# A change to a kernel

A Trainium2 kernel in Tile for eight cores. Each change is traced through the code before it is run; then its result is given, and at the end why.

## The inputs

From the reference program:

~~~python
D_MODEL = 1024
BATCH = 1
SEQ = 512
DEPTH = 2
CTX_LEN = 256
GRID_W = 64
RMS_EPS = 1e-6
D_FF = 4 * D_MODEL
RW_HEADS = 8
RW_HEAD_DIM = 64
RW_WIDTH = RW_HEADS * RW_HEAD_DIM
RW_DECAY_RANK = 64
RW_ICLR_RANK = 64
RW_GATE_RANK = 128
RW_VRES_RANK = 32
RW_GN_EPS = 64e-5
RW_SPLIT = (RW_WIDTH, 2 * RW_WIDTH, 3 * RW_WIDTH,
            3 * RW_WIDTH + RW_DECAY_RANK,
            3 * RW_WIDTH + 2 * RW_DECAY_RANK,
            3 * RW_WIDTH + 2 * RW_DECAY_RANK + RW_ICLR_RANK,
            3 * RW_WIDTH + 2 * RW_DECAY_RANK + 2 * RW_ICLR_RANK)
RW_COLS = 3 * RW_WIDTH + 2 * RW_DECAY_RANK + 2 * RW_ICLR_RANK + RW_GATE_RANK
GLA_HEADS = 4
GLA_DK = 64
GLA_DV = 128
GLA_KW = GLA_HEADS * GLA_DK
GLA_VW = GLA_HEADS * GLA_DV
GLA_QKV_W = 2 * GLA_KW + GLA_VW
GLA_GATE_RANK = 16
GLA_TAU = 16.0
GLA_CHUNK = 64
GLA_SPLIT = (GLA_QKV_W, GLA_QKV_W + GLA_GATE_RANK, GLA_QKV_W + 2 * GLA_GATE_RANK)
GLA_COLS = GLA_QKV_W + 2 * GLA_GATE_RANK + GLA_VW
~~~

The reference program's inputs, by name, type and shape, before any split over the cores:

~~~text
x: bfloat16 [1, 512, 1024]
c: bfloat16 [1, 1024]
ctx: bfloat16 [1, 256, 1024]
c_ctx: bfloat16 [1024]
w_in: bfloat16 [2, 1024, 5536]
rw_mu: bfloat16 [2, 1920]
rw_w0: bfloat16 [2, 2, 512]
rw_w_up: bfloat16 [2, 2, 64, 512]
rw_a0: bfloat16 [2, 2, 512]
rw_a_up: bfloat16 [2, 2, 64, 512]
rw_g_up: bfloat16 [2, 128, 512]
rw_k_k: bfloat16 [2, 512]
rw_k_a: bfloat16 [2, 512]
rw_r_k: bfloat16 [2, 8, 64]
rw_gn_w: bfloat16 [2, 512]
rw_gn_b: bfloat16 [2, 512]
rw_vres_down: bfloat16 [1, 512, 32]
rw_vres_up: bfloat16 [1, 32, 512]
rw_vres_bias: bfloat16 [1, 512]
rw_out: bfloat16 [2, 512, 1024]
gla_conv: bfloat16 [2, 3, 1024]
gla_alpha_up: bfloat16 [2, 2, 16, 256]
gla_alpha_bias: bfloat16 [2, 2, 256]
gla_norm_w: bfloat16 [2, 128]
gla_out: bfloat16 [2, 512, 1024]
merge_out: bfloat16 [2, 1024, 1024]
mlp_w1: bfloat16 [2, 1024, 4096]
mlp_w2: bfloat16 [2, 4096, 1024]
ada_w: bfloat16 [2, 1024, 6144]
ada_b: bfloat16 [2, 6144]
norm_mix_pre: bfloat16 [2, 1024]
norm_mix_post: bfloat16 [2, 1024]
norm_ffn_pre: bfloat16 [2, 1024]
norm_ffn_post: bfloat16 [2, 1024]
~~~

## The kernel

This version passes the check below. Parts that the changes do not touch are left out, as marked.

~~~python
import math
import concourse.bass as bass
import concourse.tile as tile
from concourse import mybir
BF = mybir.dt.bfloat16
F32 = mybir.dt.float32
AF = mybir.ActivationFunctionType
OP = mybir.AluOpType
GROUPS = [list(range(8))]
EIGHT = ("core_a", "core_b", "hbm")
DBG = None
def input_shard_spec():
# ... lines 13 to 38 left out
HALF = (slice(0, 64), slice(64, 128))
LAT = slice(0, 512)
CTX = slice(512, 768)
# ... lines 42 to 44 left out
        self.kern, self.engine, self.ins = kern, engine, ins
# ... lines 46 to 53 left out
class Kern:
    def __init__(self, tc, ins, outs):
        self.tc, self.nc, self.ins, self.out = tc, tc.nc, ins, outs[0]
# ... lines 57 to 66 left out
    def p2(self):
        return self.pp.tile([128, 1024], F32, name="p2", tag="p2", bufs=2)
    def p1(self):
        return self.pp.tile([128, 512], F32, name="p1", tag="p1", bufs=4)
    def mm(self, out, lhsT, rhs, start=True, stop=True):
        return self.nc.tensor.matmul(out, lhsT, rhs, start=start, stop=stop)
    def warm(self, n, behind=None):
        ps = self.p1()
# ... lines 75 to 78 left out
    def act(self, out, in_, func=AF.Copy, **kw):
        i = self.nc.scalar.activation(out, in_, func, **kw)
        if func in (AF.Tanh, AF.Ln):
            assert (func == AF.Tanh) == (self.tset == 0)
            self.after(i, self.tload, False)
            self.tops.append(i)
        return i
    def after(self, a, b, sync=True):
        c = mybir.DependencyClass.Sync if sync else mybir.DependencyClass.NoSync
        self.tc.add_manual_dep(a.ins, b.ins.name, mybir.DependencyInfo(c, mybir.DependencyReason.DATA), reason="order")
# ... lines 89 to 99 left out
    def allgather(self, dst, src, pat):
        with self.tc.collective(replica_groups=GROUPS, shared_outs=[dst], sems=1) as cc:
            n = cc.remote_dma_broadcast_einops(dst, src, remote_sem=cc.sems[0], repeat=pat)
            cc.wait_inc(cc.sems[0], n, acquire=[dst])
    def alltoall(self, dst, src, pat):
        with self.tc.collective(replica_groups=GROUPS, shared_outs=[dst], sems=1) as cc:
            n = cc.remote_dma_broadcast_einops(dst, src, remote_sem=cc.sems[0], rearrange=pat)
            cc.wait_inc(cc.sems[0], n, acquire=[dst])
# ... lines 108 to 110 left out
        self.act(out, in_, AF.Ln, scale=scale, bias=b)
        self.tops.append(self.act(out, out, AF.Exp, scale=-0.5))
# ... lines 113 to 115 left out
    def consts(self):
        nc, cp = self.nc, self.cp
        g = nc.gpsimd
        ident = cp.tile([128, 128], F32, name="ident")
# ... lines 120 to 122 left out
        self.ident = ident
        self.idb = cp.tile([128, 128], BF, name="idb")
# ... lines 125 to 131 left out
    def consts_late(self):
        nc, cp = self.nc, self.cp
        g = nc.gpsimd
        ident = self.ident
# ... lines 136 to 173 left out
        self.fb = []
# ... lines 175 to 190 left out
        self.after(nc.vector.tensor_scalar(out=self.incg[:], in0=inc[:], scalar1=1.0 / 16, scalar2=None, op0=OP.mult), self.scins, False)
# ... lines 192 to 207 left out
        dv = nc.vector
        mDT = cp.tile([128, 64], BF, name="mDT")
        mMG = cp.tile([128, 128], BF, name="mMG")
        self.after(dv.scalar_tensor_tensor(out=mDT[:], in0=stx[:], scalar=-1.0, in1=m16[:], op0=OP.mult, op1=OP.mult), self.scins, False)
        self.after(dv.tensor_copy(out=mMG[:, 0:64], in_=stx[:]), self.scins, False)
        self.after(dv.tensor_copy(out=mMG[:, 64:128], in_=inc[:]), self.scins, False)
# ... lines 214 to 216 left out
        self.after(dv.tensor_tensor(out=mD[:], in0=stt[:], in1=m16[:], op=OP.mult), self.scins, False)
        self.after(dv.tensor_tensor(out=mL2[:], in0=stt[:], in1=m32[:], op=OP.mult), self.scins, False)
        self.after(dv.tensor_tensor(out=mL1[:], in0=mL2[:], in1=mD[:], op=OP.subtract), self.scins, False)
        self.after(dv.tensor_tensor(out=mL2[:], in0=stt[:], in1=mL2[:], op=OP.subtract), self.scins, False)
        self.mDT, self.mMG, self.mD, self.mL1, self.mL2 = mDT, mMG, mD, mL1, mL2
    def vecs_a(self):
        nc, ins = self.nc, self.ins
        cc = self.cp.tile([16, 128], BF, name="cc")
# ... lines 225 to 234 left out
        self.cc, self.vra, self.xr = cc, vr, xr
    def silu_c(self):
        nc = self.nc
        ps = self.pp.tile([128, 2048], BF, name="pt", tag="p2", bufs=2)
# ... lines 239 to 241 left out
        th = self.cp.tile([128, 2, 8], F32, name="cth")
# ... lines 243 to 254 left out
        nc, ins, pid = self.nc, self.ins, self.pid
# ... lines 256 to 280 left out
        ps2 = self.pp.tile([128, 2048], BF, name="pt", tag="p2", bufs=2)
# ... lines 282 to 287 left out
    def layer_consts(self, l, behind=None):
# ... lines 289 to 307 left out
        kks = self.sp.tile([128, 2, 64], BF, name="kks", tag="kks", bufs=2)
        v.tensor_scalar(out=kks[:], in0=self.selk[:], scalar1=vf[:, 12:13], scalar2=None, op0=OP.mult)
        self.kks = kks
# ... lines 311 to 315 left out
        nc, ins, pid = self.nc, self.ins, self.pid
# ... lines 317 to 344 left out
    def load_small(self, l):
        nc, ins = self.nc, self.ins
# ... lines 347 to 361 left out
        if l == 1:
            vd = self.wp.tile([128, 32], BF, name="wvd")
# ... lines 364 to 368 left out
    def load_tail(self, l, gate):
        nc, ins = self.nc, self.ins
# ... lines 371 to 374 left out
        wo = self.wp.tile([128, 8, 1024], BF, name="wo")
        wm = self.wp.tile([128, 8, 1024], BF, name="wm")
# ... lines 377 to 381 left out
        self.wo, self.wm, self.w1, self.w2 = wo, wm, w1, w2
# ... lines 383 to 389 left out
    def ada(self, l, behind=None):
        nc, aw = self.nc, self.aw
        mine = self.cp.tile([128, 6, 2], F32, name="mod_mine", tag="mod_mine%d" % l)
        ps = self.p1()
# ... lines 394 to 401 left out
        every = self.cp.tile([128, 8, 12], F32, name="mod_all", tag="mod_all%d" % l)
        self.allgather(every[:], mine[:].rearrange("p j a -> p (j a)"), "R p f -> S p R f")
        self.every = every
# ... lines 405 to 418 left out
    def modv(self, l, a, m, n):
        return self.mod[l][:, m, a, :].unsqueeze(2).broadcast_to([128, 8, n])
    def rstd(self, src, n, scale=1.0):
        nc = self.nc
        sq = self.sp.tile([128, 8, 96], BF, name="sq", tag="sq")
        self.act(sq[:, :, 0:n], src, AF.Square, scale=scale)
        ps = self.p1()
        for k in range(8):
            self.rins = self.mm(ps[:, 0:n], self.ones[:], sq[:, k, 0:n], start=k == 0, stop=k == 7)
        rs = self.sp.tile([128, 96], F32, name="rs", tag="rs", bufs=2)
        self.rsq(rs[:, 0:n], ps[:, 0:n], 1.0 / 1024, 0)
        return rs
    def parts(self, n):
        return [(0, slice(0, 64), self.nc.vector)] + ([(1, slice(64, 96), self.nc.gpsimd)] if n == 96 else [])
    def bcn(self, rs, s):
        return rs[:, s].unsqueeze(1).broadcast_to([128, 8, s.stop - s.start])
    def modulate(self, l, x, n, shift, gain, rs=None):
        t = self.sp.tile([128, 8, 96], F32, name="tm", tag=("Gs", "QR")[self.alt()])
        h = self.sp.tile([128, 8, 96], BF, name="hown", tag="hown")
        rs = rs or self.rstd(x[:, :, 0:n], n)
        for a, s, e in self.parts(n):
            e.tensor_tensor(out=t[:, :, s], in0=x[:, :, s], in1=self.modv(l, a, gain, s.stop - s.start), op=OP.mult)
        for a, s, e in self.parts(n):
            e.tensor_tensor(out=t[:, :, s], in0=t[:, :, s], in1=self.bcn(rs, s), op=OP.mult)
            i = e.tensor_tensor(out=h[:, :, s], in0=t[:, :, s], in1=self.modv(l, a, shift, s.stop - s.start), op=OP.add)
            if a == 0:
                self.hins = i
        return h
    def residual(self, l, x, m, n, gain, scale=1.0):
        nc = self.nc
        t = self.sp.tile([128, 8, 96], F32, name="tm", tag=("Gs", "QR")[self.alt()])
        rs = self.rstd(m, n, scale)
        for a, s, e in self.parts(n):
            nc.vector.scalar_tensor_tensor(out=t[:, :, s], in0=m[:, :, s], scalar=scale, in1=self.modv(l, a, gain, s.stop - s.start), op0=OP.mult, op1=OP.mult)
        for a, s, e in self.parts(n):
            e.tensor_tensor(out=t[:, :, s], in0=t[:, :, s], in1=self.bcn(rs, s), op=OP.mult)
            i = e.tensor_tensor(out=x[:, :, s], in0=x[:, :, s], in1=t[:, :, s], op=OP.add)
# ... lines 456 to 461 stand in the diff
        for j, c0 in enumerate((128, 256, 384, 768)):
            for k in range(8):
                self.lrins = self.mm(p3[:, j, 0:96], self.wproj[:, k, c0:c0 + 128], h[:, k, :], start=k == 0, stop=k == 7)
        lr = self.sp.tile([128, 4, 96], BF, name="lr", tag="rd")
        self.act(lr[:], p3[:, :, 0:96])
        stage = self.bp.tile([128, 8, 4, 96], BF, name="stage", tag="stage")
        self.allgather(stage[:], lr[:], "R p k f -> S p R k f")
        return stage
    def gather(self, h, n):
        ev = self.bp.tile([128, 2, 8, 4, 96], BF, name="every", tag="every", bufs=2)
        o = [ev[:, q] if n == 96 else ev[:, q, :, :, 0:n] for q in range(2)]
        with self.tc.collective(replica_groups=GROUPS, shared_outs=o, sems=2) as cc:
            w = [cc.remote_dma_broadcast_einops(o[q], h[:, 4 * q:4 * q + 4, 0:n], remote_sem=cc.sems[q], repeat="R p k f -> S p R k f") for q in range(2)]
            for q in range(2):
                cc.wait_inc(cc.sems[q], w[q], acquire=[o[q]])
# ... lines 477 to 479 left out
    def proj(self, ev, w, c0, m, k_tiles=8, ctx=True):
        ps = self.p2()
        for k in range(k_tiles):
            self.mm(ps[0:m, 0:512], w[:, k, c0:c0 + m], self.evk(ev, k, slice(0, 64)), start=k == 0, stop=k == k_tiles - 1)
        if ctx:
            for k in range(k_tiles):
                self.mm(ps[0:m, 512:768], w[:, k, c0:c0 + m], self.evk(ev, k, slice(64, 96)), start=k == 0, stop=k == k_tiles - 1)
# ... lines 487 to 493 left out
    def projmix(self, ev, c0, m, cols, fb, big=False):
        w = self.wproj
        if big:
            pl = self.p2()
            pc = pl[:, 512:1024]
        else:
            pl, pc = self.p1(), self.p1()
# ... lines 501 to 504 left out
        for rows, col in cols:
# ... lines 506 to 508 left out
    def mix(self, i, fb):
        ps = self.p2()
        for s, o in ((LAT, LO), (CTX, CO - 512)):
            for n, j in enumerate((1, 0, 2)):
                d = self.dg[:, i, 0 if (j == 2 and i < 4) else j, :]
                self.mm(ps[:, s], d, fb[:, s.start + o + j - 1:s.stop + o + j - 1], start=n == 0, stop=n == 2)
        return ps
    def alt(self):
        self.altn = getattr(self, "altn", 0) + 1
        return self.altn % 2
    def it(self, i, name, shape, dt):
        return self.sp.tile(shape, dt, name=name, tag="i%d" % i)
    def mm768(self, ps, lhsT, rhs, m=128, po=0):
# ... lines 522 to 528 left out
    def logits(self, f, up, bias):
        ps = self.p2()
        for s in (LAT, CTX):
            w = (s.stop - s.start) // 64
            for h in HALF:
                self.mm(ps[h, s].rearrange("p (c n) -> p c n", n=64), self.e0[h, :],
                        self.us[h, bias, :].unsqueeze(1).broadcast_to([64, w, 64]), True, False)
            for c in range(s.start // 64, s.stop // 64):
                for h in HALF:
                    self.mm(ps[h, 64 * c:64 * c + 64], f[h, 64 * c:64 * c + 64], self.us[h, up, :], False, 64 * c + 64 == s.stop)
        return ps
    def cums(self, lw, mask):
        ps = self.p2()
# ... lines 542 to 554 left out
    def layer(self, l, x, hown, ev, stage):
        nc, sp = self.nc, self.sp
        dv, po = nc.vector, nc.gpsimd
        rcol, gcol = (l == 1), (l == 0)
        full = slice(0, 128)
        A0, A1 = HALF
        n = 96 if l == 0 else 64
        pv = self.pv
        fb = self.fb
        def t768(name, tag=None, dt=BF):
            return sp.tile([128, 768], dt, name=name, tag=tag or name)
        def t12(name, tag=None, dt=BF):
            return sp.tile([128, 12, 64], dt, name=name, tag=tag or name)
        vv, f_wd, f_ad, f_rk = t768("vv"), t768("f_wd"), t768("f_ad"), t768("f_rk")
        f_gd, f_gqk, ald = t768("f_gd"), t768("f_gqk"), t768("ald")
        def silu(out, ps, rows):
            th = t768("th", dt=F32)
            self.act(th[rows, :], ps[rows, 0:768], AF.Tanh, scale=0.5)
            dv.scalar_tensor_tensor(out=out[rows, :], in0=th[rows, :], scalar=1.0, in1=ps[rows, 0:768], op0=OP.add, op1=OP.mult)
        def flip(dst, src, neg=False):
            ps = self.p2()
            self.quad(64, lambda h, c: (ps[h, 64 * c:64 * c + 64], src(h, c), self.idb[h, h]))
            self.act(dst, self.c3(ps[:, 0:768]), AF.Copy, scale=-1.0 if neg else 1.0)
# ... lines 578 to 585 left out
        def cat(t):
            return t[:].rearrange("p d c -> p (d c)")
        def sel(w, src):
            ps = self.p2()
            self.mm768(ps, w, src)
            return ps
        QR = sp.tile([128, 12, 2, 64], BF, name="QR")
        Kb, Bb = t12("Kb", "qs"), t12("Bb")
        kr, rd, rkp, kq, kk = t768("kr"), t768("rd"), t768("rkp"), t768("kq"), t768("kk")
        e1, e2, e3 = t768("e1"), t768("e2"), t768("e3")
        kf, ae, tha = t768("kf"), t768("ae"), t768("tha")
        lw = t12("lw")
        def pj(i, c0, f, ps, o, ks=range(8)):
            for k in ks:
                self.mm(ps[:, 0:o], self.wproj[:, k, c0:c0 + 128], self.evk(ev, k, f), start=k == 0, stop=k == 7)
        TL, TC = slice(0, 64), slice(64, 96)
        def lat_ev(i, ps, rows, col):
            return dv.tensor_copy(out=self.seqv(fb[i][rows, LO:LO + 512]), in_=self.perm(ps[rows, 0:512], col))
        def ctx_ev(i, ps):
            self.act(fb[i][:, CO:CO + 256], ps[:, 0:256])
        with self.tc.manual_schedule(engines={mybir.EngineType.PE, mybir.EngineType.Activation, mybir.EngineType.DVE}):
            pr, pc = self.p1(), self.p1()
            pj(0, 0, TL, pr, 512)
            gate = lat_ev(0, pr, full, rcol)
# ... lines 610 to 624 stand in the diff
                lat_ev(4, pl, rows, col)
            psq = sel(self.bdo[:], kq)
            kn = t768("kn", "GQ", F32)
            self.rsq(kn[:], psq[:, 0:768], 1.0, 1)
            self.table(0)
            p_wd = self.mix(1, fb[1])
            self.act(f_wd[:], p_wd[:, 0:768], AF.Tanh)
            p_ad = self.mix(2, fb[2])
            dv.tensor_copy(out=f_ad[:], in_=p_ad[:, 0:768])
            pq = self.p1()
            pj(5, 640, TL, pq, 512, range(0, 4))
            ps = self.logits(f_wd, 0, 2)
            thw = t768("thw", dt=F32)
            self.act(thw[:], ps[:, 0:768], AF.Tanh, scale=0.5)
            pj(5, 640, TL, pq, 512, range(4, 8))
            lat_ev(5, pq, full, gcol)
            ps = sel(self.up[:], f_ad)
            self.act(tha[:], ps[:, 0:768], AF.Tanh, scale=0.5, bias=pv[:, 1:2])
            dv.tensor_scalar(out=lw[:], in0=self.c3(thw[:]), scalar1=1.0, scalar2=-0.5 * math.exp(-0.5), op0=OP.add, op1=OP.mult)
            dv.tensor_scalar(out=ae[:], in0=tha[:], scalar1=0.5, scalar2=0.5, op0=OP.mult, op1=OP.add)
            dv.tensor_scalar(out=kf[:], in0=tha[:], scalar1=pv[:, 2:3], scalar2=pv[:, 3:4], op0=OP.mult, op1=OP.add)
            pk = sel(cat(self.kks), f_rk)
            dv.tensor_tensor(out=kk[:], in0=pk[:, 0:768], in1=kn[:], op=OP.mult)
            ps = self.cums(lw, self.inc)
            self.act(e3[:], ps[:, 0:768], AF.Exp, scale=-1.0)
            ps1 = self.cums(lw, self.stx)
            pq2 = self.p1()
            pj(5, 640, TC, pq2, 256)
            self.act(e1[:], ps1[:, 0:768], AF.Exp)
            self.act(e2[:], ps[:, 0:768], AF.Exp)
            ctx_ev(5, pq2)
            dv.tensor_tensor(out=ae[:], in0=ae[:], in1=e3[:], op=OP.mult)
            dv.tensor_tensor(out=Bb[:], in0=self.c3(kk[:]), in1=self.c3(ae[:]), op=OP.mult)
            dv.tensor_tensor(out=QR[:, :, 0, :], in0=self.c3(kk[:]), in1=self.c3(e1[:]), op=OP.mult)
            dv.tensor_tensor(out=QR[:, :, 1, :], in0=self.c3(rd[:]), in1=self.c3(e2[:]), op=OP.mult)
# ... lines 660 to 666 left out
        MG = sp.tile([128, 12, 128], BF, name="MG")
        X = t12("X", "lw")
        V = sp.tile([128, 12, 128], BF, name="V")
        ZQ = sp.tile([128, 12, 2, 64], BF, name="ZQ")
        Bt, Kt = t12("Bt"), t12("Kt")
        lg = t12("lg")
        ge2, ge3 = t768("ge2"), t768("ge3", "th2")
        st = {}
        def bc(m, k):
            return m[:].unsqueeze(1).broadcast_to([128, k, m.shape[1]])
        def qr(h, c):
            return QR[h, c, :, :].rearrange("p a t -> p (a t)")
        def copy(eng, out, in_):
            return self.act(out, in_) if eng == "a" else dv.tensor_copy(out=out, in_=in_)
        def four(name, g, lhsT, rhs):
            ps = st[name] = self.p1()
            self.quad(128, lambda h, c: (ps[h, 128 * (c - g):128 * (c - g) + 128], lhsT(h, c), rhs(h, c)), range(g, g + 4))
        def v_mm(g):
            four("v%d" % g, g, lambda h, c: vv[:, 64 * c:64 * c + 64], lambda h, c: self.idv[:])
        def v_ev(g, eng, _=None):
            copy(eng, V[:, g:g + 4, :], st["v%d" % g][:].rearrange("p (c t) -> p c t", c=4))
        def m_mm(g):
            four("m", g, lambda h, c: Kb[h, c, :], qr)
        def m_ev(g, eng):
            copy(eng, MG[:, g:g + 4, :], st["m"][:].rearrange("p (c t) -> p c t", c=4))
            po.tensor_tensor(out=MG[:, g:g + 4, :], in0=MG[:, g:g + 4, :], in1=bc(self.mMG, 4), op=OP.mult)
        def f_mm(src):
            ps = st["f"] = self.p2()
            self.quad(64, lambda h, c: (ps[h, 64 * c:64 * c + 64], src(h, c), self.idb[h, h]))
        def f_ev(dst, eng, neg=False):
            p3 = self.c3(st["f"][:, 0:768])
            if neg:
                self.act(dst, p3, AF.Copy, scale=-1.0)
            else:
                copy(eng, dst, p3)
        def keys():
            dv.tensor_tensor(out=kr[:], in0=st["selk"][:, 0:768], in1=kf[:], op=OP.mult)
# ... lines 704 to 712 stand in the diff
            dv.scalar_tensor_tensor(out=vv[A1, :], in0=thv[A1, :], scalar=1.0, in1=pv4[A1, 0:768], op0=OP.add, op1=OP.mult)
            if l == 0:
                self.vfirst = self.cp.tile([64, 768], BF, name="vfirst")
                po.tensor_copy(out=self.vfirst[:], in_=vv[A0, :])
            p5 = self.mix(5, fb[5])
# ... lines 718 to 730 stand in the diff
                m_ev(0, "v")
                m_mm(4)
                gps = self.logits(ald, 1, 3)
                yield
                l2 = t768("l2", "GQ", F32)
                self.act(l2[:], gps[:, 0:768], AF.Abs)
                self.act(l2[:], l2[:], AF.Exp, scale=-1.0)
                m_ev(4, "v")
                v_mm(0)
                v_mm(4)
                f_mm(lambda h, c: QR[h, c, 0, :])
                yield
                self.act(l2[:], l2[:], AF.Ln, bias=1.0)
                v_ev(0, "v", "v")
                v_ev(4, "a", "v")
                m_mm(8)
                v_mm(8)
                yield
                dv.scalar_tensor_tensor(out=lg[:].rearrange("p c t -> p (c t)"), in0=gps[:, 0:768], scalar=0.0, in1=l2[:], op0=OP.min, op1=OP.subtract)
                m_ev(8, "a")
                v_ev(8, "v", "v")
                f_ev(ZQ[:, :, 1, :], "a")
                f_mm(lambda h, c: Bb[h, c, :])
# ... lines 754 to 772 stand in the diff
                vfr = self.vfirst
# ... lines 774 to 812 stand in the diff
            pc = self.cums(lg, self.incg)
            if l == 0:
                pg = self.p1()
                for k in range(8):
                    self.mm(pg[A1, 0:256], self.wgate[:, k, 256:320], self.evk(ev, k, TC), start=k == 0, stop=k == 7)
            yield
            self.act(ge3[:], pc[:, 0:768], AF.Exp, scale=-1.0)
            self.act(ge2[:], pc[:, 0:768], AF.Exp)
            st["glam"] = self.lastv(pc, "glam")
            if l == 0:
                self.act(gs2[A1, :, TC], pg[A1, 0:256].rearrange("p (s f) -> p s f", s=8))
            ps = sel(cat(self.selgk), f_gqk)
            yield
            dv.tensor_tensor(out=ki[:], in0=self.c3(ps[:, 0:768]), in1=self.c3(ge3[:]), op=OP.mult)
            ps = sel(cat(self.selgq), f_gqk)
            yield
            dv.tensor_tensor(out=qs[:], in0=self.c3(ps[:, 0:768]), in1=self.c3(ge2[:]), op=OP.mult)
            f_mm(lambda h, c: ki[h, c, :])
            yield
            f_ev(kt[:], "a")
            yield
            ps = self.p2()
            for i in range(12):
# ... lines 836 to 841 stand in the diff
            self.quad(64, lambda h, c: (ps[h, 64 * c:64 * c + 64], ki[h, c, :], qs[h, c, :]))
            yield
            self.act(SC[:], self.c3(ps[:, 0:768]))
            po.tensor_tensor(out=SC[:], in0=SC[:], in1=bc(self.inc, 12), op=OP.mult)
            po.memset(gs2[A0, :, :], 0.0)
            pg = self.p2()
            for k in range(8):
                self.mm(pg[A1, 0:512], self.wgate[:, k, 256:320], self.evk(ev, k, TL), start=k == 0, stop=k == 7)
                yield
            self.act(gs2[A1, :, TL], pg[A1, 0:512].rearrange("p (s f) -> p s f", s=8))
        inn, out_ = inner(), outer()
        with self.tc.manual_schedule(engines={mybir.EngineType.PE, mybir.EngineType.Activation, mybir.EngineType.DVE}):
            ps = self.p2()
            self.quad(64, lambda h, c: (ps[h, 64 * c:64 * c + 64], QR[h, c, 0, :], Bb[h, c, :]))
            self.act(X[:], self.c3(ps[:, 0:768]))
            for g in range(0, 12, 4):
                ps = self.p1()
                self.quad(128, lambda h, c: (ps[h, 128 * (c - g):128 * (c - g) + 128], Bb[h, c, :], qr(h, c)), range(g, g + 4))
                p3 = ps[:].rearrange("p (c t) -> p c t", c=4)
                dv.tensor_tensor(out=DT[:, g:g + 4, :], in0=p3[:, :, 0:64], in1=bc(self.mDT, 4), op=OP.mult)
                self.act(HT[:, g:g + 4, :], p3[:, :, 64:128], AF.Copy, scale=-1.0)
            pv4 = self.mix(4, fb[4])
            thv = t768("th", dt=F32)
# ... lines 865 to 881 stand in the diff
            po.tensor_tensor(out=HT[:], in0=HT[:], in1=bc(self.inc, 12), op=OP.mult)
            for _ in inn:
                pass
            for g, e in ((0, "v"), (6, "a")):
                ps = self.p1()
                self.quad(64, lambda h, c: (ps[h, 64 * (c - g):64 * (c - g) + 64], MG[h, c, 0:64], V[h, c, 0:64]), range(g, g + 6))
                copy(e, ZQ[:, g:g + 6, 0, :], self.c3(ps[:, 0:384]))
            next(out_)
            UW = sp.tile([128, 12, 128], BF, name="UW")
            for g, e in ((0, "a"), (4, "v"), (8, "a")):
                ps = self.p1()
                self.quad(128, lambda h, c: (ps[h, 128 * (c - g):128 * (c - g) + 128], TT[h, c, :], ZQ[h, c, :, :].rearrange("p a t -> p (a t)")), range(g, g + 4))
                copy(e, UW[:, g:g + 4, :], ps[:].rearrange("p (c t) -> p c t", c=4))
            next(out_)
            Pm, Qb = t12("Pm", "lw"), t12("Qb", "f_wd")
            for s in (slice(0, 384), slice(384, 768)):
                a, z = s.start // 64, s.stop // 64
                ps = self.p1()
                for h in HALF:
                    self.mm(ps[h, 0:384].rearrange("p (c n) -> p c n", n=64), self.idb[h, h],
                            self.idb[h, h].unsqueeze(1).broadcast_to([64, 6, 64]), True, False)
                for c in range(a, z):
                    for h in HALF:
                        self.mm(ps[h, 64 * (c - a):64 * (c - a) + 64], UW[h, c, 64:128], Bt[h, c, :], False, c + 1 == z)
                self.act(Pm[:, a:z, :], self.c3(ps[:, 0:384]))
                ps = self.p1()
                for c in range(a, z):
                    for h in HALF:
                        o = ps[h, 64 * (c - a):64 * (c - a) + 64]
                        self.mm(o, Kt[h, c, :], V[h, c, 0:64], True, False)
                        self.mm(o, Bt[h, c, :], UW[h, c, 0:64], False, True)
                dv.tensor_copy(out=Qb[:, a:z, :], in_=self.c3(ps[:, 0:384]))
            next(out_)
            St = t12("St", "kf")
            po.memset(St[:, 0, :], 0.0)
# ... lines 917 to 947 left out
        glam, KV, qs, SC = (st[k] for k in ("glam", "KV", "qs", "SC"))
# ... lines 949 to 966 left out
        dv.tensor_tensor(out=bv[:, 0:hw], in0=bon[:, 0:hw], in1=vh[:, 0:hw], op=OP.mult)
        dv.tensor_scalar(out=bv[:, 0:hw], in0=bv[:, 0:hw], scalar1=self.gnb, scalar2=None, op0=OP.add)
# ... lines 969 to 971 left out
        def ymm(ps, c, lhsT, rhs, last=False):
# ... lines 973 to 995 left out
        def put(rows, col, fn):
# ... lines 997 to 1004 left out
            else:
                for i, h in enumerate(HALF):
                    if col:
                        fn(ysend[rows, :, 32 * i:32 * i + 32], h, lambda ap, h=h: ap[h, 0:256].rearrange("p (w r) -> p r w", r=8))
                    else:
                        fn(ysend[rows, 4 * i:4 * i + 4, 0:64], h, lambda ap, h=h: ap[h, 0:256].rearrange("p (r w) -> p r w", w=64))
        yb = sp.tile([128, 384], BF, name="yb", tag="Bb")
        dv.tensor_copy(out=yb[:, 0:hw], in_=yr[:, 0:hw])
        yc = self.p1()
# ... lines 1014 to 1016 left out
        var = self.p1()
        last = self.mm(var[:, 0:hw], self.om[:], ysq[:, 0:hw])
        rv = sp.tile([128, 384], F32, name="rv", tag="th")
        self.rsq(rv[:, 0:hw], var[:, 0:hw], 1.0, 2)
        yn = sp.tile([128, 384], F32, name="yn", tag="GQ")
        ym = sp.tile([128, 384], BF, name="ym", tag="ge2")
        dv.tensor_tensor(out=yn[:, 0:hw], in0=yc[:, 0:hw], in1=rv[:, 0:hw], op=OP.mult)
        dv.scalar_tensor_tensor(out=ym[:, 0:hw], in0=yn[:, 0:hw], scalar=self.gnw, in1=bv[:, 0:hw], op0=OP.mult, op1=OP.add)
# ... lines 1025 to 1027 left out
        put(A0, rcol, lambda o, h, s: rwkv.append(dv.tensor_tensor(out=o, in0=s(gsb), in1=s(ym), op=OP.mult)))
        gs = self.bp.tile([128, 8, 2, 96], BF, name="gsend", tag="stage")
        self.table(0, lasts)
        sg = sp.tile([128, 8, 96], F32, name="sg", tag="UW")
        self.sgins = self.act(sg[A1, :, 0:n], gg_[A1, :, 0:n], AF.Tanh, scale=0.5)
        self.table(1)
        i = sgi = dv.scalar_tensor_tensor(out=sg[A1, :, 0:n], in0=sg[A1, :, 0:n], scalar=1.0, in1=gg_[A1, :, 0:n], op0=OP.add, op1=OP.mult)
        for j in rwkv:
            self.after(i, j, False)
        for j in (0, 1):
            rows = full
            pg = self.p2()
            for s in ([LAT, CTX] if l == 0 else [LAT]):
                f = slice(0, 64) if s is LAT else slice(64, 96)
                for k in range(8):
# ... lines 1043 to 1050 stand in the diff
        ya = sp.tile([128, 8, 96], BF, name="ya", tag="ki")
        self.alltoall(ya[:, :, 0:n], ysend[:, :, 0:n], "R p S f -> S p R f")
        gm = sp.tile([128, 8, 2, 96], BF, name="gm")
        self.alltoall(gm[:, :, :, 0:n], gs[:, :, :, 0:n], "R p S k f -> S p R k f")
        self.tail(l, x, gm, sg, ya, n)
    def tail(self, l, x, gm, sg, ya, n):
        nc, sp = self.nc, self.sp
        A1 = slice(64, 128)
        pv = self.pv
        tg = gm[:].rearrange("p r k f -> p (r k) f")
        sq = sp.tile([128, 8, 96], BF, name="sq", tag="sq")
        nc.vector.tensor_tensor(out=sq[A1, :, 0:n], in0=ya[A1, :, 0:n], in1=ya[A1, :, 0:n], op=OP.mult)
        ps = self.p1()
        p3 = ps[:].rearrange("p (r f) -> p r f", f=128)
        for g in range(4):
            self.mm(p3[:, g, 0:n], self.og[A1, :], sq[A1, 2 * g, 0:n], True, False)
            og = self.mm(p3[:, g, 0:n], self.og[A1, :], sq[A1, 2 * g + 1, 0:n], False, True)
        rg = sp.tile([128, 4, 96], F32, name="rg", tag="ZQ")
        self.rsq(rg[A1, :, 0:n], p3[A1, 0:4, 0:n], 1.0 / 128, 0)
        self.table(0)
        self.act(tg[:, :, 0:n], tg[:, :, 0:n], AF.Tanh, scale=0.5)
        self.table(1)
        t = sp.tile([128, 8, 96], F32, name="tm", tag=("Gs", "QR")[self.alt()])
        nc.vector.tensor_tensor(out=t[A1, :, 0:n], in0=ya[A1, :, 0:n], in1=sg[A1, :, 0:n], op=OP.mult)
        t4 = t[A1, :, :].rearrange("p (g j) f -> p g j f", j=2)
        yg = sp.tile([128, 8, 96], BF, name="yg", tag="qs")
# ... lines 1077 to 1080 left out
        pa = self.p2()
        pb = [self.p1(), self.p1()]
# ... lines 1083 to 1092 left out
        z1 = sp.tile([128, 8, 96], F32, name="tm", tag=("Gs", "QR")[self.alt()])
# ... lines 1094 to 1120 left out
        for j in range(4):
            ps = self.proj(ev, self.w1, 128 * j, 128, ctx=ctx)
            r = sp.tile([128, 768], BF, name="relu", tag=("Bt", "Kt")[j % 2])
            self.act(r[:, 0:nt], ps[:, 0:nt], AF.Relu)
            nc.vector.tensor_tensor(out=hid[j][:, 0:nt], in0=r[:, 0:nt], in1=r[:, 0:nt], op=OP.mult)
        send = [self.bp.tile([128, 8, 4, 96], BF, name="msend", tag="stage"),
                self.bp.tile([128, 8, 4, 96], BF, name="msend", tag="every", bufs=2)]
        recv = [None, None]
        for j in range(8):
            ps = self.p2()
            for s in ([LAT, CTX] if ctx else [LAT]):
# ... lines 1132 to 1135 left out
            e(send[q][:, :, j % 4, 0:64], ps[:, 0:512].rearrange("p (s f) -> p s f", f=64))
            if ctx:
                e(send[q][:, :, j % 4, 64:96], ps[:, 512:768].rearrange("p (s f) -> p s f", f=32))
            if j % 4 == 3:
                if q == 0:
                    r = recv[q] = self.bp.tile([128, 8, 4, 96], BF, name="mrecv", tag="every", bufs=2)
                else:
                    r = recv[q] = self.wp.tile([128, 8, 4, 96], BF, name="mrecv1", tag="w1")
                if ctx:
                    self.alltoall(r[:].rearrange("p r k f -> p r (k f)"), send[q][:].rearrange("p r k f -> p r (k f)"), "R p S f -> S p R f")
                else:
                    self.alltoall(r[:, :, :, 0:n], send[q][:, :, :, 0:n], "R p S k f -> S p R k f")
        pf = self.p2()
        pf3 = pf[:].rearrange("p (r f) -> p r f", f=128)
        for q in range(2):
# ... lines 1151 to 1156 stand in the diff
    def inverse(self, X, DT, slot):
        nc, sp = self.nc, self.sp
        shp = [128, 12, 64]
        tags = {'D': 'f_wd', 'L1': 'tha', 'L2': 'kf', 'TT0': 'f_ad', 'P2': 'kq', 'P2T': 'ae', 'P4': 'e1', 'TT1': 'kk', 'P4T': 'e3'}
        def nt(name, tag=None):
            return sp.tile(shp, BF, name=name, tag=tags[tag or name])
        def bc(m, k=12):
            return m.unsqueeze(1).broadcast_to([128, k, 64])
        D, L1, L2, TT = nt("D"), nt("L1"), nt("L2"), nt("TT0")
        nc.vector.tensor_tensor(out=D[:], in0=X[:], in1=bc(self.mD[:]), op=OP.mult)
        nc.gpsimd.tensor_tensor(out=L1[:], in0=X[:], in1=bc(self.mL1[:]), op=OP.mult)
        nc.gpsimd.tensor_tensor(out=L2[:], in0=X[:], in1=bc(self.mL2[:]), op=OP.mult)
        nc.vector.tensor_tensor(out=TT[:], in0=DT[:], in1=bc(self.ids[:]), op=OP.add)
        def prod(out, lhsT, rhs, eng, add=None):
            for g in (0, 6):
                ps = self.p1()
                for i in range(g, g + 6):
                    for h in HALF:
                        r = self.idb[h, h] if rhs is None else rhs[h, i, 0:64]
                        o = ps[h, 64 * (i - g):64 * (i - g) + 64]
                        self.mm(o, lhsT[h, i, 0:64], r, True, not (eng == "va" and g))
                        if eng == "va" and g:
                            self.mm(o, self.idb[h, h], add[h, i, 0:64], False, True)
                p3 = self.c3(ps[:, 0:384])
                o = out[:, g:g + 6, :]
                if eng == "va" and g:
                    self.act(o, p3)
                elif add is not None:
                    nc.vector.tensor_tensor(out=o, in0=p3, in1=add[:, g:g + 6, 0:64], op=OP.add)
                elif eng == "a":
                    self.act(o, p3)
                else:
                    nc.vector.tensor_copy(out=o, in_=p3)
# ... lines 1190 to 1214 left out
    def body(self):
# ... lines 1216 to 1227 left out
        ps = self.pp.tile([128, 16, 128], BF, name="pxt", tag="p2", bufs=2)
        for k in range(8):
            nc.tensor.transpose(ps[:, k, 0:96], self.xr[:, 128 * k:128 * k + 128], self.idb[0:96, 0:96])
# ... lines 1231 to 1234 left out
        rs = self.rstd(x[:], 96)
        self.warm(16, self.rins)
        h = self.modulate(0, x, 96, 0, 1, rs)
        ev = self.gather(h, 96)
        stage = self.lowrank(h)
        self.vecs_t()
        self.warm(4, self.lrins)
        self.load_small(0)
        for l in range(2):
            self.layer_consts(l, None if l == 0 else self.zins)
            if l == 1:
                h = self.modulate(l, x, 96, 0, 1)
                self.warm(6, self.rins)
                ev = self.gather(h, 96)
                stage = self.lowrank(h)
# ... lines 1250 to 1261 stand in the diff
~~~

## The check

Each version is built for the chip and then run in the instruction-level simulator with its race detector on. The run must end, and the outputs must be finite and agree with the reference within bounds. A version can fail by a data race, a semaphore race, a deadlock, NaN or inf, wrong values, a read of memory that it has not written, or a refusal by the build. The simulator fills memory that was never written with NaN and refuses most reads of bytes that still belong to an earlier tile. Tile gives a tile its slot at its first write; tiles of one tag take their slots in the order in which the code first writes them, while other ready work may be reordered; a deadlock over slots is found when the kernel is built. The race detector takes semaphore waits and drains, with what follows from them, as order. Queue order serves between TensorE's matmuls and transposes, except in the row-tile case below; on another engine it does not order a compute instruction's write after an earlier compute instruction's read, whatever the distance. It also counts as data races, when nothing orders them, two engines on one PSUM bank and 32-partition quadrant, reads included; two matmuls from different row tiles of one tiling mode into one bank and quadrant; and two Pool instructions in which different Q7 cores both read or both write the same 16 partitions, the cores being counted from each operand's start partition. A wait on an engine's compute instruction covers its earlier compute instructions. Most reads of SBUF or PSUM bytes last written under another tensor's name are refused, padding included.

## Change 1, to the kernel above

~~~diff
--- before.py
+++ after.py
@@ -456,6 +456,28 @@
             if a == 0:
                 r = i
         return r
+    def finish(self, x, m):
+        nc, dv = self.nc, self.nc.vector
+        t = self.sp.tile([128, 8, 96], F32, name="tm", tag=("Gs", "QR")[self.alt()])
+        xb = self.sp.tile([128, 8, 64], BF, name="xb", tag="SC")
+        rs = self.rstd(m, 64)
+        dv.tensor_tensor(out=t[:, :, 0:64], in0=m, in1=self.modv(1, 0, 5, 64), op=OP.mult)
+        xo = [self.sp.tile([64, 512], BF, name="xo", tag=g) for g in ("ki", "qs")]
+        xa = [self.wp.tile([64, 8, 512], BF, name="xa", tag=g) for g in ("wo", "wm")]
+        for q in range(2):
+            k = slice(4 * q, 4 * q + 4)
+            dv.tensor_tensor(out=t[:, k, 0:64], in0=t[:, k, 0:64], in1=rs[:, 0:64].unsqueeze(1).broadcast_to([128, 4, 64]), op=OP.mult)
+            dv.tensor_tensor(out=xb[:, k, :], in0=x[:, k, 0:64], in1=t[:, k, 0:64], op=OP.add)
+            ps = self.pp.tile([128, 2048], BF, name="pt", tag="p2", bufs=2)
+            for j in range(4):
+                nc.tensor.transpose(ps[0:64, 128 * j:128 * j + 128], xb[:, 4 * q + j, :], self.idb[:])
+            self.act(xo[q][:], ps[0:64, 0:512])
+        with self.tc.collective(replica_groups=GROUPS, shared_outs=[xa[0][:], xa[1][:]], sems=2) as cc:
+            w = [cc.remote_dma_broadcast_einops(xa[q][:], xo[q][:], remote_sem=cc.sems[q], repeat="R p f -> S p R f") for q in range(2)]
+            for q in range(2):
+                cc.wait_inc(cc.sems[q], w[q], acquire=[xa[q][:]])
+        for q, e in ((0, nc.sync), (1, nc.scalar)):
+            e.dma_start(out=self.out[0, :, 512 * q:512 * q + 512].rearrange("(r p) f -> p r f", p=64), in_=xa[q][:])
     def lowrank(self, h):
         ps = self.p1()
         p3 = ps[:].rearrange("p (j f) -> p j f", j=4)
@@ -610,15 +632,16 @@
             pj(0, 0, TC, pc, 256)
             ctx_ev(0, pc)
             pl, pc = self.p1(), self.p1()
-            pj(4, 512, TL, pl, 512)
+            pj(4, 512, TL, pl, 512, range(0, 3))
             ps = self.mix(0, fb[0])
             dv.tensor_copy(out=f_rk[:], in_=ps[:, 0:768])
+            pj(4, 512, TL, pl, 512, range(3, 8))
+            pk = sel(cat(self.kks), f_rk)
             pj(4, 512, TC, pc, 256)
-            ctx_ev(4, pc)
             unstage(0, fb[1], LO, CO, rcol, dv)
             unstage(1, fb[2], LO, CO, rcol, dv)
-            pk = sel(cat(self.kks), f_rk)
             self.act(kq[:], pk[:, 0:768], AF.Square)
+            ctx_ev(4, pc)
             ps = sel(cat(self.selr), f_rk)
             self.act(rd[:], ps[:, 0:768])
             for rows, col in ((A0, rcol), (A1, gcol)):
@@ -704,9 +727,20 @@
             dv.tensor_tensor(out=Kb[:], in0=self.c3(kr[:]), in1=self.c3(e3[:]), op=OP.mult)
             po.tensor_tensor(out=rkp[:], in0=rd[:], in1=kr[:], op=OP.mult)
         def inner():
+            if l == 1:
+                dv.tensor_copy(out=vtmp[A0, :], in_=pv4[A0, 0:768])
             self.act(thv[A1, :], pv4[A1, 0:768], AF.Tanh, scale=0.5)
             self.act(vv[A0, :] if l == 0 else vf_[:], pv4[A0, 0:768])
             st["selk"] = sel(cat(self.selk), f_rk)
+            if l == 1:
+                vds = sp.tile([32, 768], BF, name="vds", tag="Kt")
+                for s in (LAT, CTX):
+                    ps = self.p1()
+                    pd = ps[0:32, 0:s.stop - s.start]
+                    self.mm(pd, self.vd[A0, :], vtmp[A0, s])
+                    self.act(vds[:, s], pd)
+                st["vda"] = vda = self.bp.tile([32, 8, 768], BF, name="vda", tag="every", bufs=2)
+                self.allgather(vda[:], vds[:], "R p f -> S p R f")
             yield
             keys()
             yield
@@ -718,13 +752,18 @@
             yield
             th = t768("th", dt=F32)
             self.act(th[:], p5[:, 0:768], AF.Tanh, scale=0.5)
-            p3 = self.mix(3, fb[3])
-            yield
-            dv.scalar_tensor_tensor(out=f_gqk[:], in0=th[:], scalar=1.0, in1=p5[:, 0:768], op0=OP.add, op1=OP.mult)
-            thd = t768("thb")
-            self.act(thd[:], p3[:, 0:768], AF.Tanh, scale=0.5)
-            po.tensor_scalar(out=f_gd[:], in0=thd[:], scalar1=0.5, scalar2=0.5, op0=OP.mult, op1=OP.add)
-            m_mm(0)
+            def gla_in():
+                dv.scalar_tensor_tensor(out=f_gqk[:], in0=th[:], scalar=1.0, in1=p5[:, 0:768], op0=OP.add, op1=OP.mult)
+            def gate_out():
+                thd = t768("thb")
+                self.act(thd[:], p3[:, 0:768], AF.Tanh, scale=0.5)
+                po.tensor_scalar(out=f_gd[:], in0=thd[:], scalar1=0.5, scalar2=0.5, op0=OP.mult, op1=OP.add)
+            if l == 0:
+                p3 = self.mix(3, fb[3])
+                yield
+                gla_in()
+                gate_out()
+                m_mm(0)
             if l == 0:
                 self.table(1)
                 yield
@@ -754,19 +793,14 @@
                 yield
             else:
                 ps = self.p2()
+                vda = st["vda"]
                 def vres(s):
                     for r in range(8):
                         self.mm(ps[0:64, s], self.vu[:], vda[:, r, s], start=r == 0, stop=r == 7)
-                f_mm(lambda h, c: QR[h, c, 0, :])
-                yield
-                m_ev(0, "v")
                 vres(LAT)
-                m_mm(4)
-                yield
-                m_ev(4, "a")
-                f_ev(ZQ[:, :, 1, :], "a")
+                yield
+                gla_in()
                 vres(CTX)
-                m_mm(8)
                 yield
                 tv = sp.tile([64, 768], F32, name="tv", tag="th")
                 dvt = sp.tile([64, 768], F32, name="dv", tag="GQ")
@@ -774,39 +808,49 @@
                 self.act(tv[:], ps[0:64, 0:768], AF.Tanh, scale=0.5, bias=pv[0:64, 4:5])
                 dv.tensor_tensor(out=self.seqv(dvt[:, 0:512]), in0=self.perm(vfr[:, 0:512], rcol), in1=self.seqv(vf_[:, 0:512]), op=OP.subtract)
                 dv.tensor_tensor(out=dvt[:, 512:768], in0=vfr[:, 512:768], in1=vf_[:, 512:768], op=OP.subtract)
-                m_ev(8, "a")
+                p3 = self.mix(3, fb[3])
+                m_mm(0)
+                yield
+                gate_out()
                 self.table(1)
-                f_mm(lambda h, c: Bb[h, c, :])
-                yield
                 dv.scalar_tensor_tensor(out=dvt[:], in0=tv[:], scalar=1.0, in1=dvt[:], op0=OP.add, op1=OP.mult)
                 dv.scalar_tensor_tensor(out=vv[A0, :], in0=dvt[:], scalar=0.5, in1=vf_[:], op0=OP.mult, op1=OP.add)
-                gps = self.logits(ald, 1, 3)
-                yield
-                f_ev(Bt[:], "a", True)
+                m_ev(0, "a")
+                m_mm(4)
+                f_mm(lambda h, c: QR[h, c, 0, :])
+                yield
+                m_ev(4, "a")
+                f_ev(ZQ[:, :, 1, :], "a")
+                v_mm(0)
+                m_mm(8)
+                gps = st["gps"] = self.logits(ald, 1, 3)
+                yield
+                v_ev(0, "v")
+                m_ev(8, "a")
+                v_mm(4)
+                v_mm(8)
+                f_mm(lambda h, c: Bb[h, c, :])
+                yield
+                v_ev(4, "a")
+                v_ev(8, "v")
+        def gla():
+            glam, KV = st["glam"], st["KV"]
+            for i in range(10):
+                dv.scalar_tensor_tensor(out=KV[:, i + 1, :], in0=KV[:, i, :], scalar=glam[:, i:i + 1], in1=KV[:, i + 1, :], op0=OP.mult, op1=OP.add)
+                yield
+        def outer():
+            qs, ki = t12("qs", "kr"), t12("ki")
+            kt, SC = t12("kt", "e2"), t12("SC")
+            st.update(qs=qs, SC=SC)
+            gs2 = st["gs2"] = sp.tile([128, 8, 96], BF, name="gsend2", tag="thb2")
+            f_ev(Bt[:], "a", True)
+            if l == 1:
+                gps = st["gps"]
                 l2 = t768("l2", "GQ", F32)
-                v_mm(0)
-                v_ev(0, "v")
-                v_mm(4)
-                v_ev(4, "a")
-                v_mm(8)
-                v_ev(8, "v")
                 self.act(l2[:], gps[:, 0:768], AF.Abs)
                 self.act(l2[:], l2[:], AF.Exp, scale=-1.0)
                 self.act(l2[:], l2[:], AF.Ln, bias=1.0)
                 dv.scalar_tensor_tensor(out=lg[:].rearrange("p c t -> p (c t)"), in0=gps[:, 0:768], scalar=0.0, in1=l2[:], op0=OP.min, op1=OP.subtract)
-        def gla():
-            glam, KV = st["glam"], st["KV"]
-            for i in range(10):
-                dv.scalar_tensor_tensor(out=KV[:, i + 1, :], in0=KV[:, i, :], scalar=glam[:, i:i + 1], in1=KV[:, i + 1, :], op0=OP.mult, op1=OP.add)
-                yield
-        def outer():
-            qs, ki = t12("qs", "kr"), t12("ki")
-            kt, SC = t12("kt", "e2"), t12("SC")
-            KV = t12("KV", "GQ", F32)
-            st.update(qs=qs, SC=SC, KV=KV)
-            gs2 = st["gs2"] = sp.tile([128, 8, 96], BF, name="gsend2", tag="thb2")
-            if l == 0:
-                f_ev(Bt[:], "a", True)
             f_mm(lambda h, c: Kb[h, c, :])
             yield
             f_ev(Kt[:], "v")
@@ -836,6 +880,7 @@
                 for h, c in ((A0, self.FW[i]), (A1, self.BW[i])):
                     self.mm(ps[h, 64 * i:64 * i + 64], kt[h, c, :], V[h, c, 64:128])
             yield
+            KV = st["KV"] = t12("KV", "GQ", F32)
             self.act(KV[:], self.c3(ps[:, 0:768]))
             st["gla"] = gla()
             ps = self.p2()
@@ -865,17 +910,6 @@
             if l == 1:
                 vtmp = t768("vtmp", "Bt")
                 vf_ = sp.tile([64, 768], F32, name="vvf", tag="UW")
-                self.act(vtmp[A0, :], pv4[A0, 0:768])
-                def vdown():
-                    ps = self.p2()
-                    for s in (LAT, CTX):
-                        self.mm(ps[0:32, s], self.vd[A0, :], vtmp[A0, s])
-                    vds = sp.tile([32, 768], BF, name="vds", tag="Kt")
-                    self.act(vds[:], ps[0:32, 0:768])
-                    vda = self.bp.tile([32, 8, 768], BF, name="vda", tag="every", bufs=2)
-                    self.allgather(vda[:], vds[:], "R p f -> S p R f")
-                    return vda
-                vda = vdown()
             unstage(3, ald, 0, 512, gcol, po)
             unstage(2, fb[3], LO, CO, rcol, po)
             TT = self.inverse(X, DT, lambda: next(inn, None))
@@ -1043,8 +1077,8 @@
                     i = self.mm(pg[rows, s], self.wgate[:, k, 128 * j:128 * j + 128], self.evk(ev, k, f), start=k == 0, stop=k == 7)
                     self.after(i, last, False)
                     self.glast = i
-                e = copy("v", gs[:, :, j, f], pg[rows, s].rearrange("p (s f) -> p s f", s=8))
-                self.after(e, sgi, False)
+                e = copy("va"[j], gs[:, :, j, f], pg[rows, s].rearrange("p (s f) -> p s f", s=8))
+                self.after(e, sgi if j == 0 else self.sgins, False)
         if l == 0:
             self.load_proj(1, gate)
             self.load_gate(1, gate)
@@ -1151,6 +1185,8 @@
             for r in range(8):
                 j = self.mm(pf3[:, 4 * q:4 * q + 4, 0:n], self.idb[:], recv[q][:, r, :, 0:n], start=r == 0, stop=r == 7)
                 self.after(j, i, False)
+        if l == 1:
+            return self.finish(x, pf3[:, :, 0:n])
         self.residual(l, x, pf3[:, :, 0:n], n, 5)
         if l == 0:
             self.dbg("xl0", x[:])
@@ -1250,12 +1286,3 @@
                 self.warm(4, self.lrins)
                 self.load_small(1)
             self.layer(l, x, h, ev, stage)
-        ps = self.p2()
-        xo = self.sp.tile([64, 1024], BF, name="xo", tag="MG")
-        for k in range(8):
-            nc.tensor.transpose(ps[0:64, 128 * k:128 * k + 128], x[:, k, 0:64], self.ident[:])
-        self.act(xo[:, 0:512], ps[0:64, 0:512])
-        nc.vector.tensor_copy(out=xo[:, 512:1024], in_=ps[0:64, 512:1024])
-        xa = self.wp.tile([64, 8, 1024], BF, name="xa", tag="wo")
-        self.allgather(xa[:], xo[:], "R p f -> S p R f")
-        nc.sync.dma_start(out=self.out[0, :, :].rearrange("(r p) f -> p r f", p=64), in_=xa[:])
~~~

### Trace

1. Hunks in order.
 (a) New `finish`: `tm` (tag Gs/QR), `xb` (SC), `xo` pair (ki, qs), `xa` pair (wo, wm), two `pt` tiles (p2), a two-semaphore collective, output DMAs on sync and scalar.
 (b) Layer head: `pj(4)` split 0..2 and 3..7; `pk` earlier; `ctx_ev(4, pc)` after the Square.
 (c) `inner`, l == 1: `vtmp` copy moves to DVE; `vds` (Kt) through two p1 tiles; `vda` (every) gathered here.
 (d) `gla_in`/`gate_out` split.
 (e) l == 1 tail of `inner` reordered; `gps` goes into `st`; `Bt` and `l2` work goes to `outer`; `KV` is created later.
 (f) `vdown` removed.
 (g) Gate copy j = 1 moves to ACT.
 (h) `tail` returns `finish`; the old output code leaves `body`.

2. (b), slots. `pr, pc` and `pl, pc` take four p1 tiles. The two `pj(4)` pieces start at k=0 and stop at k=7, so one group in `pl`'s bank is interrupted by matmuls into p2 banks only, and no `first_mm` touches `pl`. p2: `mix(0)` takes one slot and `f_rk` frees it; `pk` takes the other and the Square frees it; `sel(selr)` takes the first; `psq` needs `kq`, hence the freed second. In forced order PE never needs a slot whose reader sits behind it. `pc` is read by `ctx_ev` after the Square, which needs only `pk`, earlier on PE. No cycle.

3. (c), first read of each name. `vtmp[A0, :]` is written by `dv.tensor_copy(out=vtmp[A0, :], in_=pv4[A0, 0:768])`, and the matmuls read `vtmp[A0, s]`, the same rows. `vtmp`, `vf_` and `thv` are bound in `layer` before `inverse` first calls `next(inn, None)`. `vds[:, s]` is written for 0:512 and 512:768, covering what the allgather reads. Outputs are 512 and 256 fp32 in 32 partitions, within one bank each.
 Does the DVE read of `pv4` collide with the ACT reads of the same banks? The Trainium skill (PSUM) counts read against read as a collision, but all name one tile and Tile orders two engines on one bank of a tensor. Closed there.

4. (c), tags. `vds` takes Kt at its first write, while `Kt` is first written by `f_ev(Kt[:], "v")` in `outer`, later. `vtmp` takes Bt; `Bt` is first written by `f_ev(Bt[:], "a", True)` at the head of `outer`, after the `vtmp` matmuls. `vda` shares "every" with the live `ev`, with bufs=2. `vda` is local to `inner` now; `vres` closes over that local, set in the first trip. Removing `vdown` leaves no other user of the old name in the printed lines.

5. p2 by hand for l == 1. Trip 1: `pv4` and `selk` hold both. `keys` frees `selk`; the `vv[A1]` line frees `pv4`. Trip 3: `p5`. Trip 4: `th` is written, then `ps` for `vres`; both slots are held. Next: `gla_in` reads `p5` and frees it, then `vres(CTX)`. Next: `tv` reads `ps`, freeing it; `mix(3)` takes `p5`'s slot. Next: `gate_out` frees `p3`; `f_mm(QR)` takes `ps`'s slot. Next: `f_ev(ZQ)` frees it; `gps` takes `p3`'s. Next: `f_mm(Bb)` takes the remaining one. Both stay held while the `ZQ` products use p1. `outer` begins with `f_ev(Bt...)`, freeing one before its own `f_mm`, and `lg` frees `gps`. Before `next(out_)` only p1 tiles are requested in the printed lines. No deadlock here.

6. p1 across yields: held are `m` (0), then `m` (4), then `v0` and `m` (8), then `v4` and `v8`. At most two of four, with `prod` draining each of its own in turn. Layer 0 also holds two (`v0`, `v4`, then `m`, `v8`). The placement of the slot calls in `inverse` is left out; with slots handed from a free pool, two remain.

7. SBUF lifetimes under (d) and (e). Tag "th": `thv` is read at `vv[A1]`, then `th` is written, read by `gla_in`, and only then `tv` is written. Tag "GQ": `dvt` is consumed by the `vv[A0]` line, then `l2` in `outer`, then `KV` after the reads of `l2`. `gla` fetches `st["KV"]` when first advanced, after it is set. "UW": `vf_` is last read in the `vv[A0]` line, before `UW` is written. `v_mm(0)` follows the complete `vv[A0]` write.

8. Table sets: `act` asserts that Tanh has `tset == 0`. `thv`, `th`, `tv` and `thd` all precede `self.table(1)`, since `gate_out()` stands just above it. The Ln of `l2` follows it in `outer`. The asserts hold. `lg` is written before `cums(lg, self.incg)`, `f_gqk` before the `sel` of `selgk`, and `Bt` before `Pm`. `m_ev(0..8)` all run before `ZQ` reads `MG`.

9. (g): `copy("va"[j], ...)` returns the ACT instruction; its NoSync edge goes to `self.sgins`, also on ACT and issued earlier. j = 0 keeps DVE with `sgi`. Each `pg` is drained by one engine, and the destinations `gs[:, :, j, f]` are disjoint. Copy needs no table switch here; ACT reads PSUM and writes bf16 to SBUF legally.

10. (a), values. `residual` formed x + m·gain·rs with scale 1; `finish` forms the same, with `modv(1, 0, 5, 64)` matching `modv(l, a, gain, ...)` at l=1, a=0. The table is in set 1 for `rstd`'s Ln after `tail`'s `self.table(1)`, as the replaced `residual` needed. `xb[:, 4q+j, :]` is [128, 64], transposed to `ps[0:64, 128j:128j+128]` in bf16 with `idb`, a matching dtype. For PSUM pairs the Trainium skill asks for unit step and even runs: 128 at offsets 0, 128, 256, 384 satisfies it. `self.act(xo[q][:], ps[0:64, 0:512])` reads only written columns. Rounding to bf16 happens at `xb` rather than after the transpose, the same single rounding.

11. (a), slots. `pf` holds one p2; `pt` for q=0 takes the other; `pt` for q=1 takes `pf`'s after `rstd` and the gain product have read `m`, both issued earlier. No cycle. `xo` needs 1024 bytes against 1536 in ki and qs; `xa` 8192 against 16384 in wo and wm. `ya`, `yg`, `wo` and `wm` are used earlier in `tail`; the exact last readers are partly left out, but the tags serialise them.

12. (a), collective. Two semaphores, one per half, each waited for its own `w[q]` with `acquire=[xa[q][:]]`; no increment can serve the other wait. This has the form of `gather`. A peer's write into `xa` against a local read of `wo` is covered by declaring both in `shared_outs`. The output DMAs read `xa[0]` and `xa[1]` after acquire and write disjoint columns 0:512 and 512:1024; row r·64+p matches the old layout. `xa` is [64, 8, 512] on both sides. (h) returns before the in-place update of `x`, which nothing printed reads later.

13. Weighing. No fault follows from the printed lines. The riskiest new access is the double p2 hold by `gps` and `st["f"]` at the end of `inner`, closed by `f_ev(Bt[:], "a", True)` opening `outer` ahead of any new p2 request. Next comes the `vda` move, closed by `st["vda"]` and the first-write order of Kt and Bt. The remaining doubt is the left-out body of `inverse` with its slot calls. The forecast is that the version passes.

Verdict before the run: it passes the check (chance of passing: 82 in 100).

### Result

The version passed the check.

## Why change 1 passed

A near version deadlocked:

~~~text
concourse.bass_interp.DeadlockException: Deadlock detected!
Tile L2_3090 (needed by I-3094, InstTensorTensor from kernel.py::1192) is waiting for a slot of tag 'kf' of pool 'seq' (bufs=1); all of that tag's slots are held by kf_2779.
Tile p2_3160 (needed by I-3161, InstMatmult from kernel.py::72) is waiting for a slot of tag 'p2' (without tag= or offset=, a tile's tag is its name) of pool 'ps' (bufs=2); all of that tag's slots are held by p2_3074, p2_3157.
If the tiles on a line above must be live at the same time, raise bufs= for their tag or give some of them another tag.
[cut]
~~~

From that version to this one (the hunks that bear on the fault; 5 others are left out):

~~~diff
--- before.py
+++ after.py
@@ -734,9 +734,10 @@
             st["selk"] = sel(cat(self.selk), f_rk)
             if l == 1:
-                ps = self.p2()
+                vds = sp.tile([32, 768], BF, name="vds", tag="Kt")
                 for s in (LAT, CTX):
-                    self.mm(ps[0:32, s], self.vd[A0, :], vtmp[A0, s])
-                vds = sp.tile([32, 768], BF, name="vds", tag="Kt")
-                self.act(vds[:], ps[0:32, 0:768])
+                    ps = self.p1()
+                    pd = ps[0:32, 0:s.stop - s.start]
+                    self.mm(pd, self.vd[A0, :], vtmp[A0, s])
+                    self.act(vds[:, s], pd)
                 st["vda"] = vda = self.bp.tile([32, 8, 768], BF, name="vda", tag="every", bufs=2)
                 self.allgather(vda[:], vds[:], "R p f -> S p R f")
~~~

The riskiest spot is the first `inner` trip at l == 1. `pv4 = self.mix(4, fb[4])` still holds one p2 slot until the later `vv[A1, :]` line reads it, and `st["selk"]` holds the other until `keys()`, one yield later. p2 has `bufs=2`.

The near version asked for a third there: `ps = self.p2()` for the `self.vd` matmuls. Its message fits: `p2_3160`, needed by a matmul, waits while `p2_3074` and `p2_3157` hold the tag, likely `pv4` and `selk`. `L2_3090` waits for `kf_2779`, which `keys()` reads. PE, ACT and DVE are in `manual_schedule`, so `keys()` on DVE likely stands behind evacuations of `inverse` products that PE issues after the blocked matmul. That link is in left-out and cut text.

The deciding rule is slot count plus issue order, from the message and the code. Here `ps = self.p1()` takes a tag with `bufs=4`, and `self.act(vds[:, s], pd)` drains each piece at once. In the printed lines PE therefore asks for no third p2 before `keys()`. The earlier kernel kept `vdown()` before `inverse`, when `selk` was not yet held. The build-time deadlock yields no program.

On a chip. No chip run of this version is shown, and a pass in the simulator leaves that open.

The trace in hindsight. Step 5 carries the forecast: its trip count, "`pv4` and `selk` hold both", is the pressure that hung the near version. It never says that `vds` passing through p1 is what keeps a third p2 request out, and step 13 ranks the `gps` and `st["f"]` hold as riskiest instead. Step 6's p1 tally covers tiles held across yields and leaves out the two short p1 tiles of trip 1, which drain before the yield.

Steps 6 and 13 lean on the left-out body of `inverse`, and step 11 on left-out readers in `tail`. Step 12's cover by `shared_outs` is a guess. The run settles these doubts for the build and the simulator only.

To carry over. When a generator's work is moved into a trip of a manually scheduled section, count the PSUM slots of its tag already held there and find which later trip frees them; a request beyond `bufs` can stall PE ahead of the work that frees a slot.
